# A change to a kernel

A Trainium2 kernel in Tile. Each change is traced through the code before it is run; then its result is given, and at the end why.

## The inputs

From the reference program:

~~~python
D_MODEL = 1024
BATCH = 1
SEQ = 256
DEPTH = 2
HEAD_DIM = 64
N_SB_HEADS = 12
SB_WIDTH = N_SB_HEADS * HEAD_DIM
N_MEM_HEADS = 4
MEM_WIDTH = N_MEM_HEADS * HEAD_DIM
MEM_TOKENS = 256
MIX_WIDTH = SB_WIDTH + MEM_WIDTH
POOL_WINDOWS = (2, 4, 8, 16)
N_POOL_GROUPS = len(POOL_WINDOWS)
POOL_WIDTH = SB_WIDTH
POOL_GROUP = POOL_WIDTH // N_POOL_GROUPS
D_FF = -(-8 * D_MODEL // (3 * 256)) * 256
SB_BLOCK = 128
N_A_LAYERS = DEPTH // 2
N_B_LAYERS = DEPTH - N_A_LAYERS
EPS = 1e-6
DEPTH_2 = 1
PLE_DIM = 256
RMS_EPS = 1e-6
A_HEAD_DIM = 64
A_HEADS = D_MODEL // 128
A_WIDTH = A_HEADS * A_HEAD_DIM
MOBA_BLOCK = 256
MOBA_TOPK = 3
Q_CHUNK = 16
REL_BUCKETS = 32
REL_MAX_EXACT = REL_BUCKETS // 2
REL_MAX_DIST = 128
B_HEAD_DIM = 64
B_HEADS = D_MODEL // 128
B_WIDTH = B_HEADS * B_HEAD_DIM
DECAY_RANK = 64
ICLR_RANK = 64
GN_EPS = 64e-5
A_COLS = 4 * A_WIDTH
RW_COLS = 4 * B_WIDTH + DECAY_RANK + ICLR_RANK
IN_COLS = A_COLS + RW_COLS + 2 * D_MODEL
_drawn_inputs = setup_inputs
def setup_inputs(seed=0):
    out = dict(first_inputs(seed))
    for name, value in second_inputs(seed + 1).items():
        if name != "x":
            out[name + "_2"] = value
    return out
def setup_inputs(seed=0):
    import zlib
    import numpy as np
    out = dict(_drawn_inputs(seed))
    spreads = {}
    factors = {'mem_norm': 8.0,
     'b_norm_mix': 6.059,
     'k_k_2': 13.474,
     'ln_x_b_2': 4.283,
     'kv_norm': 3.185,
     'b_norm_ffn': 4.811}
    for name, (base, spread) in spreads.items():
        noise = np.random.default_rng([zlib.crc32(name.encode()), seed]).standard_normal(out[name].shape)
        drawn = base * np.exp(spread * noise) if base else spread * noise
        out[name] = __import__('jax').numpy.asarray(drawn.astype(out[name].dtype))
    for name, factor in factors.items():
        out[name] = (out[name] * factor).astype(out[name].dtype)
    return out
~~~

## The kernel

This version passes the check below. Parts that the changes do not touch are left out, as marked.

~~~python
import math
from contextlib import ExitStack
import numpy as np
import concourse.bass as bass
import concourse.tile as tile
from concourse import mybir
from concourse._compat import with_exitstack
F32 = mybir.dt.float32
F32R = mybir.dt.float32r
BF16 = mybir.dt.bfloat16
I32 = mybir.dt.int32
AF = mybir.ActivationFunctionType
ALU = mybir.AluOpType
AX = mybir.AxisListType.X
PSUM = bass.MemoryType.PSUM
DRAM = bass.MemoryType.DRAM
P = 128
T = 256
NT = 2
D = 1024
HD = 64
FF = 2816
SBW = 768
EPS = 1e-6
GN_EPS = 64e-5
WINDOWS = (2, 4, 8, 16)
LEVELS = (16, 32, 64)
TOEP = 384
HEADP = 8 * (16 * 128 + 16)
GR = 2
LAG = 2
RAW, PARTS = 4, 4
def shape_constants():
    cols = {}
    i = np.arange(P)
    cols["ident"] = np.eye(P)
    t0 = []
    t1 = []
    tx = []
    for w in WINDOWS:
        s, t = i[:, None], i[None, :]
        band = ((s <= t) & (s > t - w)).astype(np.float64)
        t0.append(band / np.minimum(t + 1, w) - np.eye(P))
        t1.append(band / w - np.eye(P))
        tx.append((((s - P) > t - w)).astype(np.float64) / w)
    cols["pool0"] = np.concatenate(t0, 1)
    cols["pool1"] = np.concatenate(t1, 1)
    cols["poolx"] = np.concatenate(tx, 1)
    s2, s1 = i[:, None], i[None, :]
    cols["sbtri"] = np.concatenate([-(s2 >= s1).astype(np.float64), -np.ones((P, P))], 1)
    cols["cinc"] = (s2 <= s1).astype(np.float64) - 0.5
    cols["half"] = np.full((P, 4), 0.5)
    lev = []
    for s in LEVELS:
        r, c = i[:, None], i[None, :]
        lev.append(((r // (2 * s) == c // (2 * s)) & (r % (2 * s) >= s) & (c % (2 * s) < s)).astype(np.float64))
    cols["lev"] = np.concatenate(lev, 1)
    hot = np.zeros((P, TOEP))
    neg = np.zeros((P, TOEP))
    for x in range(TOEP):
        d = 255 - x
        if d < 0:
            neg[:, x] = -1e30
            continue
        if d < 16:
            b = d
        else:
            b = min(31, 16 + int(np.float32(np.log(np.float32(d) / np.float32(16))) / np.float32(math.log(8)) * 16))
        hot[b, x] = 1.0
    cols["hot"] = hot
    cols["neg"] = neg
    off, at = {}, 0
    for k, v in cols.items():
        off[k] = (at, v.shape[1])
        at += v.shape[1]
    return np.ascontiguousarray(np.concatenate(list(cols.values()), 1).astype(np.float32)), off
@with_exitstack
def tile_kernel(ctx: ExitStack, tc: tile.TileContext, I, const, off, out):
    nc = tc.nc
    V, S, G, PE, SP = nc.vector, nc.scalar, nc.gpsimd, nc.tensor, nc.sync
    cp = ctx.enter_context(tc.tile_pool(name="cp", bufs=1))
    wp = ctx.enter_context(tc.tile_pool(name="wp", bufs=1))
    sm = ctx.enter_context(tc.tile_pool(name="small", bufs=8))
    pacc = ctx.enter_context(tc.tile_pool(name="pacc", bufs=2, space=PSUM))
    ptr = ctx.enter_context(tc.tile_pool(name="ptr", bufs=2, space=PSUM))
    dr = ctx.enter_context(tc.tile_pool(name="dr", bufs=1, space=DRAM))
    def cload(pool, key, rows=P, r0=0):
        o, n = off[key]
        t = pool.tile([P, n], F32, name="c_" + key)
        SP.dma_start(t[r0:r0 + rows], const[r0:r0 + rows, o:o + n])
        return t
    x = [cp.tile([P, D], F32, name=f"x{t}") for t in range(NT)]
    SP.dma_start(x[0], I["x"][0, 0:P, :])
    ident = cload(cp, "ident")
    grow = cp.tile([72, P], F32, name="grow")
    gcol_at = {}
    r = 0
    for name, n in (("a_norm_mix", 8), ("mem_norm", 8), ("a_norm_ffn", 8), ("kv_norm", 8), ("b_norm_mix", 8),
                    ("b_norm_ffn", 8), ("g_pre_2", 8), ("a_scale", 6), ("final_norm", 8)):
        src = I[name] if len(I[name].shape) == 1 else I[name][0]
        SP.dma_start(grow[r:r + n], src.rearrange("(k p) -> k p", p=P))
        gcol_at[name] = r
        r += n
    NG = r
    SP.dma_start(x[1], I["x"][0, P:T, :])
    gcol = cp.tile([P, 80], F32, name="gcol")
    ps = ptr.tile([P, 512], F32, name="tr")
# ... lines 108 to 112 left out
    one = cp.tile([P, 1], F32, name="one")
    V.memset(one, 1.0)
    def aux(k):
        return pacc.tile([P, 512], F32, name=f"aux{k}", bufs=2)
    def gains(name, c):
        a = gcol_at[name] + c
        return gcol[:, a:a + 1]
    def newton(y, v, h, n):
        w = sm.tile([P, 8], F32, name="rs_w")[:, :n]
        V.tensor_scalar(y.bitcast(I32), v.bitcast(I32), -0.5, 1597463007.0, op0=ALU.mult, op1=ALU.add)
        for _ in range(3):
            if n == 1:
                V.scalar_tensor_tensor(w, y, h, y, op0=ALU.mult, op1=ALU.mult)
            else:
                V.tensor_mul(w, y, y)
                V.tensor_mul(w, w, h)
            V.scalar_tensor_tensor(y, w, 1.5, y, op0=ALU.add, op1=ALU.mult)
        return y
    def rsqrt(v, n):
        h = sm.tile([P, 8], F32, name="rs_h")[:, :n]
        V.tensor_scalar(h, v, -0.5, None, op0=ALU.mult)
        return newton(sm.tile([P, 8], F32, name="rs_y")[:, :n], v, h, n)
    def rstd_from(y, ss):
        v = sm.tile([P, 2], F32, name="ms")
        V.tensor_scalar(v[:, 0:1], ss, 1.0 / D, EPS, op0=ALU.mult, op1=ALU.add)
        V.tensor_scalar(v[:, 1:2], ss, -0.5 / D, -0.5 * EPS, op0=ALU.mult, op1=ALU.add)
        return newton(y, v[:, 0:1], v[:, 1:2], 1)
    def rstd_of(src, name=None):
        ss = sm.tile([P, 2], F32, name="ss")
        junk = sm.tile([P, D], BF16, name="junk", bufs=1)
        S.activation(junk, src, AF.Square, accum_out=ss[:, 0:1])
        y = sm.tile([P, 1], F32, name="rs_y1") if name is None else cp.tile([P, 1], F32, name=name)
        return rstd_from(y, ss[:, 0:1])
    granules = {}
    def load_granule(srcs, nk, n, gain=None, k0=0):
        raw = wp.tile([P, 512 * GR], F32, name="raw", bufs=RAW)
        hi = wp.tile([P, 512 * GR], F32R, name="whi", bufs=PARTS)
        lo = wp.tile([P, 512 * GR], F32R, name="wlo", bufs=PARTS)
# ... lines 151 to 166 left out
    def granule(key, srcs, nk, n, gain=None, k0=0):
        if key in granules:
            return granules.pop(key)
        granules[key] = load_granule(srcs, nk, n, gain, k0)
        return granules[key]
    def mm3(acc, act, k, w, kk, first, last):
        ah, al = act
        wh, wl = w
        PE.matmul(acc, ah[:, k], wh[:, kk], start=first, stop=False)
        PE.matmul(acc, ah[:, k], wl[:, kk], start=False, stop=False)
        PE.matmul(acc, al[:, k], wh[:, kk], start=False, stop=last)
    def block(name, wsrc, kc, ranges, act, gain=None):
        n = sum(b - a for a, b in ranges)
        acc = pacc.tile([P, 512], F32, name="acc", bufs=2)
        for k0 in range(0, kc, GR):
            srcs = [wsrc[k0 * P:(k0 + GR) * P, a:b] for a, b in ranges]
            w = granule((name, ranges[0], k0), srcs, GR, n, gain, k0)
            for kk in range(GR):
                k = k0 + kk
                mm3(acc[:, :n], act, k, w, kk, k == 0, k == kc - 1)
            yield "step"
        return acc[:, :n]
    def parts(pool, tag, kc, bufs):
        return (pool.tile([P, kc, P], F32R, name=tag + "h", bufs=bufs),
                pool.tile([P, kc, P], F32R, name=tag + "l", bufs=bufs))
    def split(dst, c0, n, src, scale=None):
        h, l = dst
        hv = h[:, c0:c0 + n].rearrange("p a b -> p (a b)")
        lv = l[:, c0:c0 + n].rearrange("p a b -> p (a b)")
        if scale is None:
            S.activation(hv, src, AF.Copy)
            V.tensor_sub(lv, src, hv.bitcast(F32))
        else:
            S.activation(hv, src, AF.Copy, scale=scale)
            V.scalar_tensor_tensor(lv, src, scale, hv.bitcast(F32), op0=ALU.mult, op1=ALU.subtract)
    def transposed(src, n, ps=None):
        if ps is None:
            ps = ptr.tile([P, 512], F32, name="tr")
        for c in range(n):
            PE.transpose(ps[:, c * P:(c + 1) * P], src[:, c * P:(c + 1) * P], ident)
        return ps[:, :n * P]
    def prep(src, dst, scale=None):
        for q in range(2):
            split(dst, 4 * q, 4, transposed(src[:, 512 * q:512 * q + 512], 4), scale)
    NOSYNC = mybir.DependencyInfo(mybir.DependencyClass.NoSync, mybir.DependencyReason.DATA)
    def log_exp_tables(after):
        ld = S.add_instruction(mybir.InstLoadActFuncSet(name=nc.get_next_instruction_name(), ins=[], outs=[],
                                                        act_func_set_id=6))
        tc.add_manual_dep(ld.ins, after.ins.name, NOSYNC, reason="tables")
        return ld
    def behind(ins, ld):
        tc.add_manual_dep(ins.ins, ld.ins.name, NOSYNC, reason="tables")
    left, right = [], []
    def open_pool(name, side="left"):
        st = ExitStack()
        p = st.enter_context(tc.tile_pool(name=name, bufs=1, side=side))
        (left if side == "left" else right).append((name, st))
        return p
    def close_pool(name):
        s_ = left if left and left[-1][0] == name else right
        assert s_[-1][0] == name, (name, s_)
        s_.pop()[1].close()
    flags = set()
    pools = {}
    def pool_of(name, side="left"):
        if name not in pools:
            pools[name] = open_pool(name, side)
        return pools[name]
    def last_out(t, name):
        if t == NT - 1:
            close_pool(name)
            flags.add("closed " + name)
    b1 = pool_of("b1")
    ff = pool_of("ff", "right")
    def act1():
        return parts(b1, "actT", 8, 5)
    KT, MV = {}, {}
    shared = {}
    def mem_start():
        la = pools["la"]
        mm = [la.tile([P, D], F32, name="mem", bufs=2) for _ in range(2)]
        for m in range(2):
            SP.dma_start(mm[m], I["mem"][0, m * P:(m + 1) * P, :])
        acts = [act1() for _ in range(2)]
        for m in range(2):
            prep(mm[m], acts[m])
        shared["mem"] = acts, [rstd_of(mm[m]) for m in range(2)]
    def mem_kv(layer):
        acts, rst = shared["mem"]
        KT[layer] = b1.tile([P, 2, T], F32, name=f"KT{layer}")
        MV[layer] = [b1.tile([P, 256], F32, name=f"MV{layer}{m}") for m in range(2)]
# ... lines 258 to 266 left out
        for m in range(2):
            kt = b1.tile([P, 256], F32, name="memk", bufs=2)
# ... lines 269 to 271 left out
    def mem_attention(layer, q, cat):
        qT = b1.tile([P, 2, P], F32, name="mqT")
        S.activation(qT.rearrange("p a b -> p (a b)"), transposed(q, 2), AF.Copy, scale=HD ** -0.5)
        pm = b1.tile([P, 4, T], F32, name="mP")
        nm = sm.tile([P, 4], F32, name="mnm")
        den = sm.tile([P, 4], F32, name="mden")
# ... lines 278 to 289 left out
        rd = sm.tile([P, 4], F32, name="mrd")
        V.reciprocal(rd, den)
        pT = b1.tile([P, 2, 4, P], F32, name="mPT")
        for m in range(2):
            ps = ptr.tile([P, 512], F32, name="tr")
# ... lines 295 to 303 left out
        o = b1.tile([P, 4, HD], F32, name="mo")
# ... lines 305 to 307 left out
    def add_to_x(t, cb, acc):
        V.tensor_add(x[t][:, cb:cb + 512], acc, x[t][:, cb:cb + 512])
    def project_out(t, layer, cat):
        for cb in range(0, D, 512):
            acc = yield from block(layer + "wo", I[layer + "_w_out"][0], 8, [(cb, cb + 512)], cat)
            add_to_x(t, cb, acc)
    def ffn(t, layer):
# ... lines 315 to 318 left out
        c = sm.tile([P, 2], F32, name="ffc", bufs=4)
        V.tensor_scalar(c[:, 0:1], r, 0.5, None, op0=ALU.mult)
        V.tensor_mul(c[:, 1:2], c[:, 0:1], r)
        NB = FF // 256
        down = None
        hT = {}
        for j in range(NB + 1):
            if j < NB:
                acc = yield from block(layer + "gu", wgu, 8, [(256 * j, 256 * j + 256), (FF + 256 * j, FF + 256 * j + 256)],
                                       act, layer + "_norm_ffn")
                th = ff.tile([P, 256], F32, name="th", bufs=3)
# ... lines 330 to 346 left out
    def layer_a(t):
        la = pool_of("la")
        if t == 1:
            zero = la.tile([P, HEADP // 16], F32, name="zero")
# ... lines 351 to 353 left out
        if t == 0:
            shared["pool"] = [cload(la, "pool0"), cload(la, "pool1")]
            shared["poolx"] = cload(la, "poolx", 32, 96)
            wg = la.tile([P, 8, 192], F32, name="wg")
# ... lines 358 to 370 left out
        proj[t] = la.tile([P, D], F32, name=f"proj{t}")
# ... lines 372 to 379 left out
        pT = la.tile([P, 6, P], F32, name="poolT", bufs=2)
        for half in range(2):
            ps = ptr.tile([P, 512], F32, name="tr")
# ... lines 383 to 393 left out
        for half in range(2):
            ps = ptr.tile([P, 512], F32, name="tr")
# ... lines 396 to 411 left out
    def layer_b(t):
        lb = pool_of("lb")
        if t == 0:
            distance_biases(lb)
            tri_f = cload(lb, "sbtri")
            shared["tri"] = lb.tile([P, 2, P], F32R, name="tri")
# ... lines 418 to 422 left out
        kT[t] = lb.tile([P, 6, P], F32, name=f"kT{t}")
        vs[t] = lb.tile([P, SBW], F32, name=f"vs{t}")
        qT[t] = lb.tile([P, 6, P], F32, name=f"qT{t}")
        qm = lb.tile([P, 256], F32, name=f"qm{t}")
        def to_T(dst, c0, n, acc, scale=None):
            tmp = lb.tile([P, 512], F32, name="tmp", bufs=2)
            S.activation(tmp[:, :n * P], acc, AF.Copy, scale=rst)
            ps = transposed(tmp, n)
            dv = dst[:, c0:c0 + n].rearrange("p a b -> p (a b)")
            if scale is None:
                V.tensor_copy(dv, ps)
            else:
                V.tensor_scalar(dv, ps, scale, None, op0=ALU.mult)
        def stick(p0, n, cat):
            W = n * P
            wt, ld = {}, []
            for o in (0, 64):
                c = o // 64
                zs, sp = {}, {}
                for j in range(t, -1, -1):
# ... lines 443 to 447 left out
                    e = lb.tile([P, 512], F32, name=f"sbe{c}", bufs=2)[:, :W]
# ... lines 449 to 457 left out
                    sh = lb.tile([P, 512], F32R, name=f"sph{c}", bufs=2)[:, :W]
                    sl = lb.tile([P, 512], F32R, name=f"spl{c}", bufs=2)[:, :W]
# ... lines 460 to 462 left out
                for j in range(t, -1, -1):
# ... lines 464 to 468 left out
                    w = lb.tile([P, 512], F32, name=f"sbe{c}", bufs=2).rearrange("p (a b) -> p a b", a=4)
# ... lines 470 to 485 left out
        acc = yield from block("q", wq, 8, [(0, 512)], act, "b_norm_mix")
        to_T(qT[t], 0, 4, acc, HD ** -0.5)
        acc = yield from block("kv", wkv, 8, [(768, 1280)], act, "kv_norm")
        S.activation(vs[t][:, :512], acc, AF.Copy, scale=rst)
        cat = act1()
        stick(0, 4, cat)
        acc = yield from block("q", wq, 8, [(512, 1024)], act, "b_norm_mix")
        to_T(qT[t], 4, 2, acc[:, :256], HD ** -0.5)
        S.activation(qm, acc[:, 256:], AF.Copy, scale=rst)
        mem_attention("b", qm, cat)
# ... lines 496 to 502 left out
        yield from ffn(t, "b")
        last_out(t, "ff")
    def bcast(pool, src, n, name, bufs=1):
        t = pool.tile([P, n], F32, name=name, bufs=bufs)
        SP.dma_start(t, bass.AP(tensor=src.tensor, offset=src.offset, ap=[[0, P], [1, n]]))
        return t
    PITCH = 8 * TOEP
    sk = dr.tile([P, 8, TOEP], F32, name="skew")
    def distance_biases(bb):
        hot = cload(bb, "hot", 32)
        neg = cload(bb, "neg", 8)
        rb = bb.tile([32, 8], F32, name="rb")
        SP.dma_start(rb, I["rel_bias_2"])
        ps = ptr.tile([P, 512], F32, name="tr")
        PE.matmul(ps[:8, :TOEP], rb, hot[:32], start=True, stop=True)
        frow = bb.tile([8, TOEP], F32, name="frow")
        V.tensor_add(frow, ps[:8, :TOEP], neg[:8])
        SP.dma_start(sk.rearrange("c h x -> h c x"), frow[:, None, :].to_broadcast([8, P, TOEP]))
    w_in = I["w_in_2"][0]
    E = {}
    def silu2(dst, src, wk, name):
        th = wk.tile([P, 512], F32, name=name)
        S.activation(th, src, AF.Tanh, scale=0.5)
        V.scalar_tensor_tensor(dst, th, 1.0, src, op0=ALU.add, op1=ALU.mult)
    act2, rsth = {}, {}
    bq, bva, sza, vz, rk_, by, yr = {}, {}, {}, {}, {}, {}, {}
    def second(t):
        r2 = pool_of("r2")
        ys_ = pool_of("ys")
        eo = pool_of("eo")
        rp = pool_of("rk")
        el = pool_of("elem")
        def spread(src, n):
            return bcast(el, src, n, "bc", 4)
        act2[t] = parts(r2, f"act2{t}", 8, 1)
        if t == 0:
# ... lines 539 to 543 left out
        ss = sm.tile([P, 2], F32, name="ss")
        junk = sm.tile([P, D], BF16, name="junk", bufs=1)
        S.activation(junk, x[t], AF.Square, accum_out=ss[:, 0:1])
        V.scalar_tensor_tensor(ss[:, 1:2], ss[:, 0:1], rf, rf, op0=ALU.mult, op1=ALU.mult)
        rst = cp.tile([P, 1], F32, name=f"rst2{t}")
        rstd_from(rst, ss[:, 1:2])
        V.tensor_mul(rst, rst, rf)
        rsth[t] = cp.tile([P, 1], F32, name=f"rsth{t}")
# ... lines 552 to 554 left out
        vz[t] = r2.tile([P, D], F32, name=f"vz{t}")
        by[t] = ys_.tile([P, 512], F32, name=f"by{t}")
        yr[t] = ys_.tile([P, 4, 2, HD], F32, name=f"yr{t}")
        rk_[t] = rp.tile([P, 1152], F32, name=f"rk{t}")
        def shifted(a, b, dsts):
# ... lines 560 to 564 left out
            col = el.tile([P, 512], F32, name="col", bufs=4)
            S.activation(col[:, :n], acc, AF.Copy, scale=rst)
            prev = el.tile([P, 512], F32, name="prev", bufs=2)
# ... lines 568 to 576 left out
            for dst in dsts:
                m = dst.shape[1]
                V.tensor_add(dst, col[:, at:at + m], prev[:, at:at + m])
                at += m
        yield from shifted(512, 1024, [rk_[t][:, 512:1024]])
        yield from shifted(1856, 2176, [vz[t][:, 832:1024], rk_[t][:, 1024:1152]])
        yield from shifted(0, 512, [rk_[t][:, 0:512]])
        yield from shifted(1024, 1536, [vz[t][:, 0:512]])
        yield from shifted(1536, 1856, [vz[t][:, 512:832]])
        if t == NT - 1:
            flags.add("shifted")
        yield "shifted"
        if t == 0:
            c = {}
            c["kkc"] = bcast(el, I["k_k_2"][0], 512, "kkc")
            c["kac"] = bcast(el, I["k_a_2"][0], 512, "kac")
            c["rkc"] = bcast(el, I["r_k_2"][0].rearrange("h d -> (h d)"), 512, "rkc")
            for nm, wn, bn in (("wup", "w_up_2", "w0_2"), ("aup", "a_up_2", "a0_2")):
                c[nm] = el.tile([65, 512], F32, name=nm)
                SP.dma_start(c[nm][:64], I[wn][0])
                SP.dma_start(c[nm][64:65], I[bn])
            c["cinc"] = cload(el, "cinc")
            c["half"] = cload(el, "half")
            for tt in range(NT):
                rwkv_elem(tt, el, eo, c)
            close_pool("elem")
            close_pool("rk")
            co = pool_of("core")
            lev = cload(co, "lev")
            ST = co.tile([P, 4, HD], F32, name="ST")
            for tt in range(NT):
                rwkv_base(tt, co)
            for tt in range(NT):
                if tt:
                    scale_state(co, ST)
                for g in range(2):
                    rwkv_core(tt, g, co, lev, ST)
            close_pool("core")
            close_pool("eo")
            flags.add("core")
        yield "core"
        gp = pool_of("gates", "right")
        mo = pool_of("moba", "right")
        acc = yield from block("win", w_in, 8, [(0, 512)], act, "both")
        if t == 0:
            shared["bkT"] = mo.tile([P, 4, T], F32, name="bkT")
        def bT(dst, acc, scale):
            tmp = mo.tile([P, 512], F32, name="btmp")
            S.activation(tmp, acc, AF.Copy, scale=rst)
            V.tensor_scalar(dst, transposed(tmp, 4).rearrange("p (a b) -> p a b", a=4), scale, None, op0=ALU.mult)
        bq[t] = mo.tile([P, 4, P], F32, name=f"bqT{t}")
        bT(bq[t], acc, HD ** -0.5)
        acc = yield from block("win", w_in, 8, [(512, 1024)], act, "both")
        bT(shared["bkT"][:, :, t * P:(t + 1) * P], acc, 1.0)
        acc = yield from block("win", w_in, 8, [(1024, 1536)], act, "both")
        bva[t] = mo.tile([P, 512], F32, name=f"bva{t}")
        S.activation(bva[t], acc, AF.Copy, scale=rst)
        acc = yield from block("win", w_in, 8, [(1536, 2048)], act, "both")
        sza[t] = mo.tile([P, 512], F32, name=f"sza{t}")
        S.activation(sza[t], acc, AF.Copy, scale=rst)
# ... lines 637 to 639 left out
        for n, nm in enumerate(("ga", "gb")):
            gates[nm] = gp.tile([P, D], F32, name=f"{nm}{t}")
            for cb in range(0, D, 512):
                c0 = 4224 + n * D + cb
                acc = yield from block("win", w_in, 8, [(c0, c0 + 512)], act, "both")
                S.activation(gates[nm][:, cb:cb + 512], acc, AF.Tanh, scale=rsth[t])
        yA = [mo.tile([P, 4, P], F32R, name=f"{n}{t}") for n in ("bqT", "sza")]
        split(yA, 0, 4, transposed(by[t], 4), 0.5)
        for cb in range(0, D, 512):
            acc = yield from block("pa", I["p_a_2"][0], 4, [(cb, cb + 512)], yA)
            gt = gates["ga"][:, cb:cb + 512]
            V.scalar_tensor_tensor(gt, gt, 1.0, acc, op0=ALU.add, op1=ALU.mult)
        merged = gates["ga"]
        if t == NT - 1:
            close_pool("moba")
        b3 = pool_of("b3")
        if t == 0:
            shared["lnw"] = bcast(b3, I["ln_x_w_2"][0], 512, "lnw")
            shared["lnb"] = bcast(b3, I["ln_x_b_2"][0], 512, "lnb")
            shared["gpost"] = bcast(b3, I["g_post_2"][0], D, "gpost")
        yB = parts(b3, "yT", 4, 2)
        rwkv_out(t, b3, yB)
        for cb in range(0, D, 512):
            acc = yield from block("pb", I["p_b_2"][0], 4, [(cb, cb + 512)], yB)
            gt = gates["gb"][:, cb:cb + 512]
            V.scalar_tensor_tensor(gt, gt, 1.0, acc, op0=ALU.add, op1=ALU.mult)
            V.tensor_add(merged[:, cb:cb + 512], merged[:, cb:cb + 512], gt)
        mT = parts(b3, "mT", 8, 2)
        prep(merged, mT, 0.5)
        ys = b3.tile([P, D], F32, name="yo", bufs=2)
# ... lines 670 to 672 left out
        V.scalar_tensor_tensor(ys, ys, rstd_of(ys), shared["gpost"], op0=ALU.mult, op1=ALU.mult)
        V.scalar_tensor_tensor(x[t], x[t], shared["rf", t], ys, op0=ALU.mult, op1=ALU.add)
        hT = parts(b3, "mT", 8, 2)
        prep(x[t], hT)
        pin = b3.tile([P, 256], F32, name="pin", bufs=1)
        SP.dma_start(pin, I["p_2"][0, 0, t * P:(t + 1) * P, :])
        pa = parts(b3, "pT", 2, 2)
        split(pa, 0, 2, transposed(pin, 2))
        e_t = b3.tile([P, D], F32, name=f"e{t}")
# ... lines 682 to 684 left out
        for cb in range(0, D, 512):
            acc = yield from block("pg", I["w_ple_gate_2"][0], 8, [(cb, cb + 512)], hT)
            th = b3.tile([P, 512], F32, name="gth", bufs=1)
            S.activation(th, acc, AF.Tanh, scale=0.5)
            V.scalar_tensor_tensor(th, th, 1.0, e_t[:, cb:cb + 512], op0=ALU.add, op1=ALU.mult)
            V.scalar_tensor_tensor(x[t][:, cb:cb + 512], th, 0.5, x[t][:, cb:cb + 512], op0=ALU.mult, op1=ALU.add)
            SP.dma_start(out[0, t * P:(t + 1) * P, cb:cb + 512], x[t][:, cb:cb + 512])
    def moba(t, mo):
        ns = P * (t + 1)
        s0 = P * (1 - t)
        kT_, va = shared["bkT"], bva
        den = sm.tile([P, 8], F32, name="bden")
        mx = sm.tile([P, 8], F32, name="bmx")
        for g in range(2):
            bias = mo.tile([P, 4, T], F32, name="bias")
            G.dma_start(bias, bass.AP(tensor=sk.tensor, offset=sk.offset + 127 + g * TOEP,
                                       ap=[[PITCH - 1, P], [2 * TOEP, 4], [1, T]]))
            pm = bias[:, :, s0:]
            for h in range(4):
                hh = 2 * h + g
                o = 64 * g
                if h % 2 == 0:
                    sc = ptr.tile([P, 512], F32, name="tr")
                sv = sc[:, (h % 2) * 256:(h % 2) * 256 + ns]
                PE.matmul(sv, bq[t][o:o + 64, h], kT_[o:o + 64, h, :ns], start=True, stop=True)
                V.tensor_tensor_reduce(pm[:, h], sv, pm[:, h], 1.0, -3e38, ALU.add, ALU.max, mx[:, hh:hh + 1])
            V.tensor_scalar(mx[:, g:8:2], mx[:, g:8:2], -1.0, None, op0=ALU.mult)
            for h in range(4):
                hh = 2 * h + g
                S.activation(pm[:, h], pm[:, h], AF.Exp, bias=mx[:, hh:hh + 1], accum_out=den[:, hh:hh + 1])
            pT = mo.tile([P, 2, 4, P], F32, name="bPT")
            for j in range(t + 1):
                ps = ptr.tile([P, 512], F32, name="tr")
                for h in range(4):
                    PE.transpose(ps[:, h * P:(h + 1) * P], pm[:, h, j * P:(j + 1) * P], ident)
                (S.copy if j else V.tensor_copy)(pT[:, j], ps.rearrange("p (a b) -> p a b", a=4))
            po = ptr.tile([P, 512], F32, name="tr")
            for h in range(4):
                hh = 2 * h + g
                for j in range(t + 1):
                    PE.matmul(po[:, h * HD:h * HD + HD], pT[:, j, h], va[j][:, hh * HD:hh * HD + HD],
                              start=(j == 0), stop=(j == t))
            rd = sm.tile([P, 4], F32, name="brd")
            V.reciprocal(rd, den[:, g:8:2])
            V.tensor_mul(by[t].rearrange("p (h two d) -> p h two d", h=4, two=2)[:, :, g],
                         po[:, :256].rearrange("p (h d) -> p h d", h=4), rd[:, :, None].to_broadcast([P, 4, HD]))
        V.tensor_mul(by[t], by[t], sza[t])
    def h3(ap):
        return ap.rearrange("p (h d) -> p h d", h=8)
    def b8(ap):
        return ap[:, :, None].to_broadcast([P, 8, HD])
    def rwkv_elem(t, el, eo, c):
        R, K = rk_[t][:, :512], rk_[t][:, 512:1024]
        d = {}
        def tl(name):
            tag = {"lw": "col", "aa": "col", "E2": "col", "E3": "col", "E1": "prev", "kk": "prev"}.get(name, name)
            return el.tile([P, 512], F32, name=tag, bufs={"col": 4, "prev": 2}.get(tag, 1))
        wadT = el.tile([65, 2, P], F32, name="wadT")
# ... lines 743 to 745 left out
        S.activation(wadT[:64, 0], ps[:64, :P], AF.Tanh)
        V.tensor_copy(wadT[:64, 1], ps[:64, P:2 * P])
        V.memset(wadT[64:65], 1.0)
        pw = aux(t)
        PE.matmul(pw, wadT[:, 0], c["wup"], start=True, stop=True)
        lw = tl("lw")
        S.activation(lw, pw, AF.Tanh, scale=0.5)
        cc = -0.5 * math.exp(-0.5)
        V.tensor_scalar(lw, lw, cc, cc, op0=ALU.mult, op1=ALU.add)
        pa = aux(t)
        PE.matmul(pa, wadT[:, 1], c["aup"], start=True, stop=True)
        a = tl("aa")
        S.activation(a, pa, AF.Tanh, scale=0.5)
        V.tensor_scalar(a, a, 0.5, 0.5, op0=ALU.mult, op1=ALU.add)
        pl = aux(t)
        PE.matmul(pl, c["cinc"], lw, start=True, stop=True)
        E2, E3, E1 = tl("E2"), tl("E3"), tl("E1")
        S.activation(E2, pl, AF.Exp)
        S.activation(E3, pl, AF.Exp, scale=-1.0)
        V.tensor_sub(E1, pl, lw)
        S.activation(E1, E1, AF.Exp)
        pm = aux(t)
        for j in range(4):
            PE.matmul(pm[:, 4 * j:4 * j + 4], lw[:, j * P:(j + 1) * P], c["half"], start=True, stop=True)
        d["mid"] = eo.tile([P, 16], F32, name=f"mid{t}")
        V.tensor_copy(d["mid"], pm[:, :16])
        kk = tl("kk")
        G.tensor_mul(kk, K, c["kkc"])
        sq = tl("sq")
        S.activation(sq, kk, AF.Square)
        n2 = sm.tile([P, 8], F32, name="n2")
        V.reduce_sum(n2, h3(sq), axis=AX)
        V.tensor_scalar(n2, n2, 1e-24, None, op0=ALU.max)
        rs = rsqrt(n2, 8)
        V.tensor_mul(h3(kk), h3(kk), b8(rs))
        k2 = tl("k2")
        V.scalar_tensor_tensor(k2, a, -1.0, c["kac"], op0=ALU.add, op1=ALU.mult)
        V.scalar_tensor_tensor(k2, k2, 1.0, K, op0=ALU.add, op1=ALU.mult)
        own = eo if t == 0 else el
        d["bt"] = own.tile([P, 512], F32, name="bt")
        d["kt"] = own.tile([P, 512], F32, name="kt")
        V.tensor_mul(d["bt"], kk, a)
        V.tensor_mul(d["bt"], d["bt"], E3)
        V.tensor_mul(d["kt"], k2, E3)
        V.tensor_mul(E2, E2, R)
        V.scalar_tensor_tensor(E1, kk, -1.0, E1, op0=ALU.mult, op1=ALU.mult)
        G.tensor_mul(sq, R, c["rkc"])
        V.tensor_mul(sq, sq, k2)
        d["bon"] = pools["ys"].tile([P, 8], F32, name=f"bon{t}")
        V.reduce_sum(d["bon"], h3(sq), axis=AX)
        d["AR"] = eo.tile([P, 4, 2, P], F32, name=f"AR{t}")
        d["bT"] = eo.tile([P, 4, P], F32, name=f"wbT{t}")
        d["kT"] = eo.tile([P, 4, P], F32, name=f"wkT{t}")
        for n, (src, dst) in enumerate(((E1, d["AR"][:, :, 0]), (d["bt"], d["bT"]), (d["kt"], d["kT"]), (E2, d["AR"][:, :, 1]))):
            (S.copy if n % 2 else V.tensor_copy)(dst, transposed(src, 4, aux(t)).rearrange("p (a b) -> p a b", a=4))
        E[t] = d
    def cols_of(tl3, s, which):
        v = tl3.rearrange("p h (n two s) -> p h n two s", two=2, s=s)
        return v[:, :, :, which]
    lsk = [dr.tile([8, HEADP], F32, name=f"lsk{t}") for t in range(NT)]
    xsk = [dr.tile([8, HEADP], F32, name=f"xsk{t}") for t in range(NT)]
    def of_rows(sk_, g):
        return bass.AP(tensor=sk_.tensor, offset=sk_.offset + 4 * g * HEADP, ap=[[P, P], [HEADP, 4], [1, P]])
    def of_blocks(sk_):
        return bass.AP(tensor=sk_.tensor, offset=sk_.offset, ap=[[HEADP // 8, 64], [P, 16], [1, 16]])
    def keep(ap, step, op):
        G.affine_select(ap, ap, pattern=[[0, 4], [step, P]], base=0, channel_multiplier=-step, compare_op=op, fill=0.0)
    def rwkv_base(t, co):
        AR, bTt = E[t]["AR"], E[t]["bT"]
        E[t]["L"] = []
        for g in range(2):
            o = 64 * g
            pL = aux(g)
            for h in range(4):
                PE.matmul(pL[:, h * P:(h + 1) * P], AR[o:o + 64, h, 0], bTt[o:o + 64, h], start=True, stop=True)
            L = co.tile([P, 4, P], F32, name=f"L{g}", bufs=2)
            S.copy(L, pL.rearrange("p (a b) -> p a b", a=4))
            keep(L, -1, ALU.is_gt)
            G.dma_start(of_rows(lsk[t], g), L)
            E[t]["L"].append(L)
        Lb = co.tile([64, 16, 16], F32, name="Lb")
        SP.dma_start(Lb, of_blocks(lsk[t]))
        Xb = co.tile([64, 16, 16], F32, name="Xb")
        tb = co.tile([64, 16, 16], F32, name="tb")
        G.affine_select(Xb, one[:64, 0:1, None].to_broadcast([64, 16, 16]), pattern=[[1, 16], [-1, 16]], base=0,
                        channel_multiplier=0, compare_op=ALU.is_equal, fill=0.0)
        for j in range(15):
            n = 15 - j
            V.tensor_mul(tb[:, :n, :j + 1], Lb[:, j + 1:, j:j + 1].to_broadcast([64, n, j + 1]),
                         Xb[:, j:j + 1, :j + 1].to_broadcast([64, n, j + 1]))
            V.tensor_add(Xb[:, j + 1:, :j + 1], Xb[:, j + 1:, :j + 1], tb[:, :n, :j + 1])
        SP.dma_start(of_blocks(xsk[t]), Xb)
    def rwkv_core(t, g, co, lev, ST):
        d = E[t]
        AR, bTt, kTt = d["AR"], d["bT"], d["kT"]
        o = 64 * g
        def t4(name, bufs=1):
            return co.tile([P, 4, P], F32, name=f"{name}{g}", bufs=bufs)
        L = d["L"][g]
        idb = ident[:, None, :].to_broadcast([P, 4, P])
        X, Z = t4("X"), t4("Z")
        SP.dma_start(X, of_rows(xsk[t], g))
        ps = aux(g)
        for h in range(4):
            PE.transpose(ps[:, h * P:(h + 1) * P], X[:, h], ident)
        V.tensor_copy(Z, ps.rearrange("p (a b) -> p a b", a=4))
        pB = aux(g)
        for h in range(4):
            PE.matmul(pB[:, h * P:(h + 1) * P], bTt[o:o + 64, h], AR[o:o + 64, h, 1], start=True, stop=True)
        MB = t4("MB")
        S.copy(MB, pB.rearrange("p (a b) -> p a b", a=4))
        keep(MB, 1, ALU.is_ge)
        KA, MK = t4("KA"), t4("MK")
        for q in range(2):
            pK = aux(g)
            for h2 in range(2):
                h = 2 * q + h2
                PE.matmul(pK[:, h2 * 256:h2 * 256 + 256], kTt[o:o + 64, h], AR[o:o + 64, h], start=True, stop=True)
            pv = pK.rearrange("p (h w t) -> p h w t", h=2, w=2)
            S.copy(KA[:, 2 * q:2 * q + 2], pv[:, :, 0])
            S.copy(MK[:, 2 * q:2 * q + 2], pv[:, :, 1])
        keep(KA, 1, ALU.is_gt)
        keep(MK, 1, ALU.is_ge)
        for n, s in enumerate(LEVELS):
            Lm = t4("Lm")
            G.tensor_mul(Lm, L, lev[:, None, n * P:(n + 1) * P].to_broadcast([P, 4, P]))
            T1 = t4("T1", 2)
            G.affine_select(T1, one[:, 0:1, None].to_broadcast([P, 4, P]), pattern=[[0, 4], [1, P]], base=0,
# ... lines 874 to 877 left out
            for h in range(4):
                PE.matmul(ptv[:, h], Lm[:, h], Z2[:, h], start=True, stop=True)
            V.tensor_add(cols_of(T1, s, 1), ptv, cols_of(idb, s, 1))
            px = aux(g)
            pxv = px.rearrange("p (w h n s) -> p w h n s", w=2, h=4, s=s)
            for h in range(4):
                PE.matmul(pxv[:, 0, h], X[:, h], cols_of(T1, s, 1)[:, h], start=True, stop=True)
            V.tensor_copy(Z2, pxv[:, 0])
            if s < 64:
                for h in range(4):
                    PE.matmul(pxv[:, 1, h], T1[:, h], X1[:, h], start=True, stop=True)
                S.copy(X1, pxv[:, 1])
        pr_ = aux(g)
        for h in range(4):
            hh = 2 * h + g
            PE.matmul(pr_[:, h * HD:h * HD + HD], KA[:, h], vz[t][:, hh * HD:hh * HD + HD], start=True, stop=(t == 0))
            if t:
                PE.matmul(pr_[:, h * HD:h * HD + HD], AR[o:o + 64, h, 0], ST[o:o + 64, h], start=False, stop=True)
        rhs = co.tile([P, 256], F32, name=f"rhs{g}")
        V.tensor_copy(rhs, pr_[:, :256])
        pu = aux(g)
        for h in range(4):
            PE.matmul(pu[:, h * HD:h * HD + HD], Z[:, h], rhs[:, h * HD:h * HD + HD], start=True, stop=True)
        U = co.tile([P, 256], F32, name=f"U{g}")
        S.copy(U, pu[:, :256])
        if t == 0:
            pS = aux(g)
            for h in range(4):
                hh = 2 * h + g
                so = pS[o:o + 64, h * HD:h * HD + HD]
                PE.matmul(so, d["kt"][:, hh * HD:hh * HD + HD], vz[t][:, hh * HD:hh * HD + HD], start=True, stop=False)
                PE.matmul(so, d["bt"][:, hh * HD:hh * HD + HD], U[:, h * HD:h * HD + HD], start=False, stop=True)
            S.copy(ST[o:o + 64], pS[o:o + 64, :256].rearrange("p (a b) -> p a b", a=4))
        yps = aux(g)
        for h in range(4):
            hh = 2 * h + g
            yo = yps[:, h * HD:h * HD + HD]
            PE.matmul(yo, MK[:, h], vz[t][:, hh * HD:hh * HD + HD], start=True, stop=False)
            if t:
                PE.matmul(yo, AR[o:o + 64, h, 1], ST[o:o + 64, h], start=False, stop=False)
            PE.matmul(yo, MB[:, h], U[:, h * HD:h * HD + HD], start=False, stop=True)
        V.tensor_copy(yr[t][:, :, g], yps[:, :256].rearrange("p (a b) -> p a b", a=4))
    def scale_state(co, ST):
        ms = sm.tile([P, 16], F32, name="ms16")
        V.tensor_add(ms, E[0]["mid"], E[1]["mid"])
        S.activation(ms, ms, AF.Exp)
        V.tensor_mul(ST, ST, ms.rearrange("p (a b) -> p a b", b=4)[:, :, 0:1].to_broadcast([P, 4, HD]))
    def rwkv_out(t, co, yB):
        yps = yr[t].rearrange("p a b c -> p (a b c)")
        mean = sm.tile([P, 8], F32, name="gnm")
        V.reduce_sum(mean, h3(yps), axis=AX)
        V.tensor_scalar(mean, mean, 1.0 / HD, None, op0=ALU.mult)
        y = co.tile([P, 512], F32, name="ry")
        V.tensor_sub(h3(y), h3(yps), b8(mean))
        sq = co.tile([P, 512], F32, name="rsq")
        S.activation(sq, y, AF.Square)
        var = sm.tile([P, 8], F32, name="gnv")
        V.reduce_sum(var, h3(sq), axis=AX)
        V.tensor_scalar(var, var, 1.0 / HD, GN_EPS, op0=ALU.mult, op1=ALU.add)
        rs = rsqrt(var, 8)
        V.tensor_mul(h3(y), h3(y), b8(rs))
        V.tensor_mul(y, y, shared["lnw"])
        V.tensor_add(y, y, shared["lnb"])
        V.tensor_mul(h3(sq), h3(vz[t][:, :512]), b8(E[t]["bon"]))
        V.tensor_add(y, y, sq)
        silu2(sq, vz[t][:, 512:], co, "rth")
        V.tensor_mul(y, y, sq)
        split(yB, 0, 4, transposed(y, 4), 0.5)
    def stream(t):
        yield from layer_a(t)
        yield from layer_b(t)
        yield from second(t)
    streams = [stream(t) for t in range(NT)]
    at, wait = [0] * NT, [None] * NT
    done = [False] * NT
    def advance(t):
        if done[t] or (wait[t] and wait[t] not in flags):
            return False
        tok = next(streams[t], None)
        if tok is None:
            done[t] = True
        elif tok == "step":
            at[t] += 1
            wait[t] = None
        elif tok == "aside":
            wait[t] = None
        else:
            wait[t] = tok
        return True
    while not all(done):
        moved = advance(0)
        while not done[1] and (at[1] < at[0] - LAG or not moved):
            if not advance(1):
                break
            moved = True
        assert moved
    while right:
        right.pop()[1].close()
    while left:
        left.pop()[1].close()
_INS = ['x', 'mem', 'mem_norm', 'a_norm_mix', 'a_w_in', 'a_w_group', 'a_scale', 'a_w_mem_kv', 'a_w_out', 'a_norm_ffn',
        'a_w_gu', 'a_w_down', 'kv_norm', 'w_kv', 'b_norm_mix', 'b_w_q', 'b_w_mem_kv', 'b_w_out', 'b_norm_ffn', 'b_w_gu',
        'b_w_down', 'final_norm', 'p_2', 'g_pre_2', 'w_in_2', 'rel_bias_2', 'mu_shift_2', 'w0_2', 'w_up_2', 'a0_2',
        'a_up_2', 'k_k_2', 'k_a_2', 'r_k_2', 'ln_x_w_2', 'ln_x_b_2', 'p_a_2', 'p_b_2', 'w_out_2', 'g_post_2',
        'w_ple_up_2', 'w_ple_gate_2']
def kernel(**inputs):
    import concourse.bacc as _bacc
    from concourse.bass_utils import run_bass_kernel_spmd as _run
    nc = _bacc.Bacc("TRN2", target_bir_lowering=False, num_devices=1)
    arrays, args = {}, {}
    for name in _INS:
        a = np.ascontiguousarray(inputs[name])
        arrays[f"in_{name}_dram"] = a
        args[name] = nc.dram_tensor(f"in_{name}_dram", a.shape, mybir.dt.from_np(a.dtype), kind="ExternalInput").ap()
    consts, off = shape_constants()
    arrays["in_shape_constants_dram"] = consts
    cap = nc.dram_tensor("in_shape_constants_dram", consts.shape, F32, kind="ExternalInput").ap()
    out = nc.dram_tensor("out_0_dram", (1, T, D), F32, kind="ExternalOutput").ap()
    with tile.TileContext(nc) as tc:
        tile_kernel(tc, args, cap, off, out)
    r = _run(nc, [arrays], core_ids=[0])
    return r.results[0]["out_0_dram"]
~~~

## The check

Each version is built for the chip and then run in the instruction-level simulator with its race detector on. The run must end, and the outputs must be finite and agree with the reference within bounds. A version can fail by a data race, a semaphore race, a deadlock, NaN or inf, wrong values, a read of memory that it has not written, or a refusal by the build. The simulator fills memory that was never written with NaN and refuses most reads of bytes that still belong to an earlier tile. Tile gives a tile its slot at its first write; tiles of one tag take their slots in the order in which the code first writes them, while other ready work may be reordered; a deadlock over slots is found when the kernel is built.

## Change 1, to the kernel above

~~~diff
--- before.py
+++ after.py
@@ -30,6 +30,7 @@
 GR = 2
 LAG = 2
 RAW, PARTS = 4, 4
+SIDE = 2
 def shape_constants():
     cols = {}
     i = np.arange(P)
@@ -587,34 +588,7 @@
             flags.add("shifted")
         yield "shifted"
         if t == 0:
-            c = {}
-            c["kkc"] = bcast(el, I["k_k_2"][0], 512, "kkc")
-            c["kac"] = bcast(el, I["k_a_2"][0], 512, "kac")
-            c["rkc"] = bcast(el, I["r_k_2"][0].rearrange("h d -> (h d)"), 512, "rkc")
-            for nm, wn, bn in (("wup", "w_up_2", "w0_2"), ("aup", "a_up_2", "a0_2")):
-                c[nm] = el.tile([65, 512], F32, name=nm)
-                SP.dma_start(c[nm][:64], I[wn][0])
-                SP.dma_start(c[nm][64:65], I[bn])
-            c["cinc"] = cload(el, "cinc")
-            c["half"] = cload(el, "half")
-            for tt in range(NT):
-                rwkv_elem(tt, el, eo, c)
-            close_pool("elem")
-            close_pool("rk")
-            co = pool_of("core")
-            lev = cload(co, "lev")
-            ST = co.tile([P, 4, HD], F32, name="ST")
-            for tt in range(NT):
-                rwkv_base(tt, co)
-            for tt in range(NT):
-                if tt:
-                    scale_state(co, ST)
-                for g in range(2):
-                    rwkv_core(tt, g, co, lev, ST)
-            close_pool("core")
-            close_pool("eo")
-            flags.add("core")
-        yield "core"
+            yield "closed ff"
         gp = pool_of("gates", "right")
         mo = pool_of("moba", "right")
         acc = yield from block("win", w_in, 8, [(0, 512)], act, "both")
@@ -652,6 +626,7 @@
         merged = gates["ga"]
         if t == NT - 1:
             close_pool("moba")
+        yield "core"
         b3 = pool_of("b3")
         if t == 0:
             shared["lnw"] = bcast(b3, I["ln_x_w_2"][0], 512, "lnw")
@@ -689,6 +664,35 @@
             V.scalar_tensor_tensor(th, th, 1.0, e_t[:, cb:cb + 512], op0=ALU.add, op1=ALU.mult)
             V.scalar_tensor_tensor(x[t][:, cb:cb + 512], th, 0.5, x[t][:, cb:cb + 512], op0=ALU.mult, op1=ALU.add)
             SP.dma_start(out[0, t * P:(t + 1) * P, cb:cb + 512], x[t][:, cb:cb + 512])
+    def rwkv():
+        el, eo = pools["elem"], pools["eo"]
+        c = {}
+        c["kkc"] = bcast(el, I["k_k_2"][0], 512, "kkc")
+        c["kac"] = bcast(el, I["k_a_2"][0], 512, "kac")
+        c["rkc"] = bcast(el, I["r_k_2"][0].rearrange("h d -> (h d)"), 512, "rkc")
+        for nm, wn, bn in (("wup", "w_up_2", "w0_2"), ("aup", "a_up_2", "a0_2")):
+            c[nm] = el.tile([65, 512], F32, name=nm)
+            SP.dma_start(c[nm][:64], I[wn][0])
+            SP.dma_start(c[nm][64:65], I[bn])
+        c["cinc"] = cload(el, "cinc")
+        c["half"] = cload(el, "half")
+        for t in range(NT):
+            yield from rwkv_elem(t, el, eo, c)
+        close_pool("elem")
+        close_pool("rk")
+        co = pool_of("core")
+        lev = cload(co, "lev")
+        ST = co.tile([P, 4, HD], F32, name="ST")
+        for t in range(NT):
+            yield from rwkv_base(t, co)
+        for t in range(NT):
+            if t:
+                scale_state(co, ST)
+            for _ in zip(*[rwkv_core(t, g, co, lev, ST) for g in range(2)]):
+                yield
+        close_pool("core")
+        close_pool("eo")
+        flags.add("core")
     def moba(t, mo):
         ns = P * (t + 1)
         s0 = P * (1 - t)
@@ -746,6 +750,11 @@
         S.activation(wadT[:64, 0], ps[:64, :P], AF.Tanh)
         V.tensor_copy(wadT[:64, 1], ps[:64, P:2 * P])
         V.memset(wadT[64:65], 1.0)
+        kk = tl("kk")
+        G.tensor_mul(kk, K, c["kkc"])
+        sq = tl("sq")
+        S.activation(sq, kk, AF.Square)
+        yield
         pw = aux(t)
         PE.matmul(pw, wadT[:, 0], c["wup"], start=True, stop=True)
         lw = tl("lw")
@@ -754,9 +763,11 @@
         V.tensor_scalar(lw, lw, cc, cc, op0=ALU.mult, op1=ALU.add)
         pa = aux(t)
         PE.matmul(pa, wadT[:, 1], c["aup"], start=True, stop=True)
+        yield
         a = tl("aa")
         S.activation(a, pa, AF.Tanh, scale=0.5)
         V.tensor_scalar(a, a, 0.5, 0.5, op0=ALU.mult, op1=ALU.add)
+        yield
         pl = aux(t)
         PE.matmul(pl, c["cinc"], lw, start=True, stop=True)
         E2, E3, E1 = tl("E2"), tl("E3"), tl("E1")
@@ -764,40 +775,43 @@
         S.activation(E3, pl, AF.Exp, scale=-1.0)
         V.tensor_sub(E1, pl, lw)
         S.activation(E1, E1, AF.Exp)
+        yield
         pm = aux(t)
         for j in range(4):
             PE.matmul(pm[:, 4 * j:4 * j + 4], lw[:, j * P:(j + 1) * P], c["half"], start=True, stop=True)
         d["mid"] = eo.tile([P, 16], F32, name=f"mid{t}")
         V.tensor_copy(d["mid"], pm[:, :16])
-        kk = tl("kk")
-        G.tensor_mul(kk, K, c["kkc"])
-        sq = tl("sq")
-        S.activation(sq, kk, AF.Square)
+        yield
         n2 = sm.tile([P, 8], F32, name="n2")
         V.reduce_sum(n2, h3(sq), axis=AX)
         V.tensor_scalar(n2, n2, 1e-24, None, op0=ALU.max)
         rs = rsqrt(n2, 8)
         V.tensor_mul(h3(kk), h3(kk), b8(rs))
+        yield
         k2 = tl("k2")
         V.scalar_tensor_tensor(k2, a, -1.0, c["kac"], op0=ALU.add, op1=ALU.mult)
         V.scalar_tensor_tensor(k2, k2, 1.0, K, op0=ALU.add, op1=ALU.mult)
         own = eo if t == 0 else el
+        yield
         d["bt"] = own.tile([P, 512], F32, name="bt")
         d["kt"] = own.tile([P, 512], F32, name="kt")
         V.tensor_mul(d["bt"], kk, a)
         V.tensor_mul(d["bt"], d["bt"], E3)
         V.tensor_mul(d["kt"], k2, E3)
+        yield
         V.tensor_mul(E2, E2, R)
         V.scalar_tensor_tensor(E1, kk, -1.0, E1, op0=ALU.mult, op1=ALU.mult)
         G.tensor_mul(sq, R, c["rkc"])
         V.tensor_mul(sq, sq, k2)
         d["bon"] = pools["ys"].tile([P, 8], F32, name=f"bon{t}")
         V.reduce_sum(d["bon"], h3(sq), axis=AX)
+        yield
         d["AR"] = eo.tile([P, 4, 2, P], F32, name=f"AR{t}")
         d["bT"] = eo.tile([P, 4, P], F32, name=f"wbT{t}")
         d["kT"] = eo.tile([P, 4, P], F32, name=f"wkT{t}")
         for n, (src, dst) in enumerate(((E1, d["AR"][:, :, 0]), (d["bt"], d["bT"]), (d["kt"], d["kT"]), (E2, d["AR"][:, :, 1]))):
             (S.copy if n % 2 else V.tensor_copy)(dst, transposed(src, 4, aux(t)).rearrange("p (a b) -> p a b", a=4))
+            yield
         E[t] = d
     def cols_of(tl3, s, which):
         v = tl3.rearrange("p h (n two s) -> p h n two s", two=2, s=s)
@@ -823,6 +837,7 @@
             keep(L, -1, ALU.is_gt)
             G.dma_start(of_rows(lsk[t], g), L)
             E[t]["L"].append(L)
+            yield
         Lb = co.tile([64, 16, 16], F32, name="Lb")
         SP.dma_start(Lb, of_blocks(lsk[t]))
         Xb = co.tile([64, 16, 16], F32, name="Xb")
@@ -834,6 +849,8 @@
             V.tensor_mul(tb[:, :n, :j + 1], Lb[:, j + 1:, j:j + 1].to_broadcast([64, n, j + 1]),
                          Xb[:, j:j + 1, :j + 1].to_broadcast([64, n, j + 1]))
             V.tensor_add(Xb[:, j + 1:, :j + 1], Xb[:, j + 1:, :j + 1], tb[:, :n, :j + 1])
+            if j % 3 == 2:
+                yield
         SP.dma_start(of_blocks(xsk[t]), Xb)
     def rwkv_core(t, g, co, lev, ST):
         d = E[t]
@@ -849,12 +866,14 @@
         for h in range(4):
             PE.transpose(ps[:, h * P:(h + 1) * P], X[:, h], ident)
         V.tensor_copy(Z, ps.rearrange("p (a b) -> p a b", a=4))
+        yield
         pB = aux(g)
         for h in range(4):
             PE.matmul(pB[:, h * P:(h + 1) * P], bTt[o:o + 64, h], AR[o:o + 64, h, 1], start=True, stop=True)
         MB = t4("MB")
         S.copy(MB, pB.rearrange("p (a b) -> p a b", a=4))
         keep(MB, 1, ALU.is_ge)
+        yield
         KA, MK = t4("KA"), t4("MK")
         for q in range(2):
             pK = aux(g)
@@ -864,6 +883,7 @@
             pv = pK.rearrange("p (h w t) -> p h w t", h=2, w=2)
             S.copy(KA[:, 2 * q:2 * q + 2], pv[:, :, 0])
             S.copy(MK[:, 2 * q:2 * q + 2], pv[:, :, 1])
+            yield
         keep(KA, 1, ALU.is_gt)
         keep(MK, 1, ALU.is_ge)
         for n, s in enumerate(LEVELS):
@@ -878,6 +898,7 @@
             for h in range(4):
                 PE.matmul(ptv[:, h], Lm[:, h], Z2[:, h], start=True, stop=True)
             V.tensor_add(cols_of(T1, s, 1), ptv, cols_of(idb, s, 1))
+            yield
             px = aux(g)
             pxv = px.rearrange("p (w h n s) -> p w h n s", w=2, h=4, s=s)
             for h in range(4):
@@ -887,6 +908,7 @@
                 for h in range(4):
                     PE.matmul(pxv[:, 1, h], T1[:, h], X1[:, h], start=True, stop=True)
                 S.copy(X1, pxv[:, 1])
+            yield
         pr_ = aux(g)
         for h in range(4):
             hh = 2 * h + g
@@ -895,11 +917,13 @@
                 PE.matmul(pr_[:, h * HD:h * HD + HD], AR[o:o + 64, h, 0], ST[o:o + 64, h], start=False, stop=True)
         rhs = co.tile([P, 256], F32, name=f"rhs{g}")
         V.tensor_copy(rhs, pr_[:, :256])
+        yield
         pu = aux(g)
         for h in range(4):
             PE.matmul(pu[:, h * HD:h * HD + HD], Z[:, h], rhs[:, h * HD:h * HD + HD], start=True, stop=True)
         U = co.tile([P, 256], F32, name=f"U{g}")
         S.copy(U, pu[:, :256])
+        yield
         if t == 0:
             pS = aux(g)
             for h in range(4):
@@ -908,6 +932,7 @@
                 PE.matmul(so, d["kt"][:, hh * HD:hh * HD + HD], vz[t][:, hh * HD:hh * HD + HD], start=True, stop=False)
                 PE.matmul(so, d["bt"][:, hh * HD:hh * HD + HD], U[:, h * HD:h * HD + HD], start=False, stop=True)
             S.copy(ST[o:o + 64], pS[o:o + 64, :256].rearrange("p (a b) -> p a b", a=4))
+        yield
         yps = aux(g)
         for h in range(4):
             hh = 2 * h + g
@@ -916,6 +941,7 @@
             if t:
                 PE.matmul(yo, AR[o:o + 64, h, 1], ST[o:o + 64, h], start=False, stop=False)
             PE.matmul(yo, MB[:, h], U[:, h * HD:h * HD + HD], start=False, stop=True)
+        yield
         V.tensor_copy(yr[t][:, :, g], yps[:, :256].rearrange("p (a b) -> p a b", a=4))
     def scale_state(co, ST):
         ms = sm.tile([P, 16], F32, name="ms16")
@@ -950,6 +976,9 @@
     streams = [stream(t) for t in range(NT)]
     at, wait = [0] * NT, [None] * NT
     done = [False] * NT
+    side = rwkv()
+    def aside(n):
+        return sum(1 for _ in zip(range(n), side))
     def advance(t):
         if done[t] or (wait[t] and wait[t] not in flags):
             return False
@@ -959,6 +988,8 @@
         elif tok == "step":
             at[t] += 1
             wait[t] = None
+            if t == 0 and "shifted" in flags:
+                aside(SIDE)
         elif tok == "aside":
             wait[t] = None
         else:
@@ -970,7 +1001,8 @@
             if not advance(1):
                 break
             moved = True
-        assert moved
+        if not moved:
+            assert aside(1)
     while right:
         right.pop()[1].close()
     while left:
~~~

### Trace

1. The hunks in order.
- `SIDE = 2`: a scheduling constant.
- `second`: the RWKV body leaves. `yield "closed ff"` is added for t=0; with the body gone, `gates` and `moba` open while `elem`, `rk` and `eo` are live. `yield "core"` moves to before `b3`.
- New generator `rwkv()`: the same constants, then elem, base and core; the two `rwkv_core` groups are interleaved with `zip`.
- `rwkv_elem`: becomes a generator; `kk` (tag `prev`) and `sq` move ahead of `pw`.
- `rwkv_base`: yields per g and per three j.
- `rwkv_core`: yields between stages, banks `aux0`/`aux1`.
- Driver: `side`, `aside(n)`, two asides per t=0 step, and `assert aside(1)` when nothing moves.

2. Is every constant present under its name? `kkc`, `kac`, `rkc`, `wup`, `aup`, `cinc` and `half` are loaded in `rwkv()` before `rwkv_elem`. `pools["elem"]` and `pools["eo"]` are looked up at the first `next(side)`, which needs "shifted" in `flags`, so `second` has opened both by then. Closed.

3. Do both streams finish `shifted` before elem begins? The flag is set when t=1 has passed its last `shifted`, and t=0 waits on that token. `rk_` and `vz` are therefore complete for both t. The `bc`, `col` and `prev` users of `shifted` also precede elem in code order.

4. Does moving `kk` upset the slots? `prev` has 2 bufs. Per t the order was E1, kk and is now kk, E1. For t=1 the pair takes the slots of t=0's kk and E1, whose last reads (`bt`, and the transpose of E1) are written earlier, inside t=0's elem. `col` still serves lw, aa, E2, E3 in order with 4 bufs. No cycle appears.

5. PSUM: `acc`, `aux0` and `aux1` have 2 bufs each, `ptr` has 2, so 8 banks, unchanged. Within one aux tag the stages are still serial, and each bank is evacuated by the next V or S instructions of its stage. An `acc` block interleaved between them uses another tag. Tile creates the semaphores for the shared engines.

6. Pool order: `close_pool("elem")` wants `left[-1]` to be elem. Between "shifted" and "core" the streams open only `gates` and `moba`, on the right. `b3` comes after `yield "core"`, hence after `core` and `eo` close. The `closed ff` wait keeps `moba` off `ff`. The order holds.

7. Space, in bytes, at the widest visible moment.
- Right: moba btmp 2048 + bkT 4096 + bqT 4096 + bva 4096 + sza 4096 + bias 4096 + bPT 4096 = 26624; gates 4×4096 = 16384; sum 43008.
- Left: r2 act2 16384 + vz 8192; ys by and yr 8192 + bon 64; eo mid 128 + bt/kt 4096 + AR 8192 + wbT/wkT 8192 = 20608; rk 9216.
- elem: bc 8192 if its widest n is 512, col 8192, prev 4096, kkc/kac/rkc 6144, wup/aup 4096, cinc 512, half 16, wadT 1024, sq/k2 4096, bt/kt 4096 = 40464.
- Left sum 103120.
- Base: wp 49152; cp about 9700; small about 5000 with junk.
- Total about 209980, against about 208 KiB.

The visible lines fit by about 3 KB. Lines in `second` are left out and padding is not exact, so the printed lines show no overflow, though the margin is thin.

8. Can `assert aside(1)` fail? `aside` counts yields. The call in which `side` finishes returns 0, even though it sets "core" on that very call. So it matters where the generator ends.
- Elem: 9 straight yields plus 4 in the transpose loop = 13, twice 26.
- Base: 2 for g plus j = 2, 5, 8, 11, 14 = 7, twice 14.
- Core: Z 1, MB 1, q 2, levels 3×2, rhs 1, U 1, the pS stage 1, yps 1 = 14 per g; zip gives 14 per t, twice 28.
- Sum 68; the 69th `next` ends it.

The t=0 steps after "shifted": four `win` blocks of 4, four gate blocks of 4, two `pa` blocks of 2 = 36, so 72 asides. The generator ends in the 35th step, where the returned count is ignored, and "core" is set before t=0 reaches `yield "core"`. The assert is not met on the printed lines.

9. Does `aside` itself lose work? `zip(range(n), side)` exhausts the range first, so `side` is not advanced without being counted. Nothing is lost there.

10. Does the other zip run both cores to their end? `zip(*[rwkv_core(t, g, co, lev, ST) for g in range(2)])` has two generators of equal length. Rounds 1 to 14 advance g=0 and then g=1 to the same yield. The 14th yield stands after the yps matmuls and before `V.tensor_copy(yr[t][:, :, g], yps[:, :256]...)`. In round 15 zip calls `next` on g=0: it runs its copy and raises StopIteration. Zip stops at once and never calls `next` on g=1. The g=1 generator is dropped at its 14th yield, and its copy is never emitted.

11. Does anything else write that half? The only printed write to `yr[t]` is that copy. For t=0 and t=1 alike, `yr[t][:, :, 1]` (the odd heads, 4×64 fp32 per partition) gets no write. ST is unaffected: `S.copy(ST[o:o + 64], ...)` stands before the 13th yield, so both halves are written.

12. Who reads it? `rwkv_out` takes `yps = yr[t].rearrange("p a b c -> p (a b c)")` and does `V.reduce_sum(mean, h3(yps), axis=AX)` over all 8 heads. Half of the bytes were never written as `yr`. They hold either the simulator's NaN fill or data of an earlier pool's tile at that address, `ys` being opened after the earlier layers' pools. Tile has no producer to wait for.

13. Remaining places: `scale_state` comes after t=0's zip, and both ST halves are written by then; `E[t] = d` follows elem's last yield and `yield from` runs it to completion. The base's last DMA to `xsk` is likewise reached. Those hold.

14. Weighing: the missing copy for g=1 is certain on every schedule and is met at the first `reduce_sum` in `rwkv_out` for t=0. A space refusal would come earlier, but no printed sum reaches the limit. The forecast is a refused read of bytes that `yr` never wrote; NaN reaching the output is the next most likely form of the same fault.

Verdict before the run: it reads memory that it has not written, or goes out of bounds (chance of passing: 3 in 100).

### Result

The version read memory that it had not written, or went out of bounds.

~~~text
RuntimeError: Attempt to read data for sbuf tensor yr0_5461 (id: 914) accessed memory that's potentially conflicting with
  - actTl_2994 (line 192, id: 500)
~~~

## Trying a fix

Steps 10 to 12 found it: `yr0_5461` (id 914) is the t=0 tile whose g=1 half gets no copy, and `actTl_2994` (id 500, line 192, in `parts`) is the earlier tile still owning its bytes. Ending the body on a yield emits both copies within zip's rounds.

~~~diff
--- before.py
+++ after.py
@@ -942,6 +942,6 @@
                 PE.matmul(yo, AR[o:o + 64, h, 1], ST[o:o + 64, h], start=False, stop=False)
             PE.matmul(yo, MB[:, h], U[:, h * HD:h * HD + HD], start=False, stop=True)
-        yield
         V.tensor_copy(yr[t][:, :, g], yps[:, :256].rearrange("p (a b) -> p a b", a=4))
+        yield
     def scale_state(co, ST):
         ms = sm.tile([P, 16], F32, name="ms16")
~~~

Round 14 now emits the copy for g=0 and then for g=1. Round 15 ends zip with nothing left in either body, so both halves of `yr` are written for both t. The count stays at 68 yields, no tile is added, and the pool sums do not change. The failing run had already built, so space and slots held. What remains is a fault behind the first read of `yr0`. Chance of passing: 90 in 100.

The patched version passed the check.

The run confirms that moving the yield behind the copy cures the fault; the patched version was not run on a chip. It gives up one split of the change: each group's final copy is now emitted with its `yps` matmuls. The `zip` line itself is unchanged, so any line later put after the last yield of `rwkv_core` would again be lost for g=1, and `zip` is the other place to mend.

## Why change 1 failed

The rule is Python's: `zip` stops at the first exhausted iterator and never resumes those after it, so with equal yield counts the code behind the last yield runs for the first generator alone. Before the change, `rwkv_core` was called plainly for each g, so its tail always ran. A chip would be harmed as well (not run): the odd heads have no writer, so their statistics and output would come from stale bytes.

The trace in hindsight. The forecast was right; step 10 decided it, and steps 11 and 12 led to the read.

Step 4: "whose last reads (`bt`, ...)" is false for kk. Its last read is `V.scalar_tensor_tensor(E1, kk, -1.0, E1, ...)`, which still precedes t=1's elem.

Step 5: "each bank is evacuated by the next V or S instructions of its stage" is false. In the failing version the reads of `pa` in `rwkv_elem` and of `yps` in `rwkv_core` stand after a yield, and for g=1 the read of `yps` is dropped. The patched version keeps the yield before the read of `pa` and passes.

Step 6: "The `closed ff` wait keeps `moba` off `ff`" is false. `last_out(t, "ff")` in t=1's `layer_b` sets that flag before t=1 sets "shifted", on which t=0 has already waited, so the added wait holds nothing back.

Step 7: "the widest visible moment" is false. Printed `core` tiles sum to 50688 bytes, against 40464 + 9216 = 49680 for elem and rk, so the peak is 1008 higher, still under about 208 KiB. That sum also rested on estimates and left-out lines.

The counts 68, 69 and 72 in step 8 hold, and the patched version keeps them. Its pass closes the doubts over space, a build deadlock and the assert.

To carry over. When straight-line code becomes generators advanced together by `zip`, check what stands after each generator's last yield: with equal yield counts, only the first one runs its tail.
